# Moving the sixth convolution piece (second half of q) of each DeltaNet head from the previous head's second half into the head's own first half

A Trainium2 kernel in raw Bass, reviewed for correctness before it was run.

## The reference

~~~python
import jax, jax.numpy as jnp
from jax import lax
import numpy as np
D_MODEL = 1024
BATCH = 1
SEQ = 1024
DEPTH = 2
RET_HEADS = 4
RET_DK = 128
RET_DV = 256
RET_CHUNK = 128
RET_QK_W = RET_HEADS * RET_DK
RET_V_W = RET_HEADS * RET_DV
DN_HEADS = 8
DN_DK = 128
DN_DV = 128
DN_CHUNK = 64
DN_QK_W = DN_HEADS * DN_DK
DN_V_W = DN_HEADS * DN_DV
CONV_K = 4
CONV_W = 2 * DN_QK_W + DN_V_W
ROPE_BASE = 10000.0
EPS = 1e-6
SPLITS = (RET_QK_W, RET_QK_W, RET_V_W, RET_V_W,
          DN_QK_W, DN_QK_W, DN_V_W, DN_V_W, DN_HEADS, DN_HEADS,
          D_MODEL, D_MODEL)
IN_W = sum(SPLITS)
kernel_name = "hybrid_retention_gated_deltanet_parallel"
def _split_points():
    pts, acc = [], 0
    for s in SPLITS[:-1]:
        acc += s
        pts.append(acc)
    return pts
def rmsnorm(x, g):
    xf = x.astype(jnp.float32)
    y = xf * lax.rsqrt(jnp.mean(xf * xf, axis=-1, keepdims=True) + EPS) * g.astype(jnp.float32)
    return y.astype(x.dtype)
def rope(x, pos):
    half = x.shape[-1] // 2
    inv_freq = jnp.power(ROPE_BASE, -jnp.arange(half, dtype=jnp.float32) / half)
    ang = pos.astype(jnp.float32)[:, None] * inv_freq[None, :]
    cos = jnp.cos(ang)[None, :, None, :]
    sin = jnp.sin(ang)[None, :, None, :]
    x1, x2 = x[..., :half], x[..., half:]
    return jnp.concatenate([x1 * cos - x2 * sin, x2 * cos + x1 * sin], axis=-1)
def l2norm(x):
    return x * lax.rsqrt(jnp.sum(x * x, axis=-1, keepdims=True) + EPS)
def causal_conv(x, w):
    c = x.shape[-1]
    return lax.conv_general_dilated(x, w[:, None, :].astype(x.dtype), window_strides=(1,),
                                    padding=[(CONV_K - 1, 0)],
                                    dimension_numbers=('NWC', 'WIO', 'NWC'),
                                    feature_group_count=c)
def retention(q, k, v):
    B, S, H, DK = q.shape
    DV = v.shape[-1]
    C = RET_CHUNK
    N = S // C
    log_g = jnp.log1p(-jnp.power(2.0, -5.0 - jnp.arange(H, dtype=jnp.float32)))
    idx = jnp.arange(C, dtype=jnp.float32)
    rel = idx[:, None] - idx[None, :]
    intra = jnp.where(rel[None] >= 0,
                      jnp.exp(jnp.maximum(rel, 0.0)[None] * log_g[:, None, None]), 0.0)
    q = q.reshape(B, N, C, H, DK)
    k = k.reshape(B, N, C, H, DK)
    v = v.reshape(B, N, C, H, DV)
    scores = jnp.einsum('bnihd,bnjhd->bnhij', q, k) * intra
    inner = jnp.einsum('bnhij,bnjhe->bnihe', scores, v)
    k_dec = k * jnp.exp((C - 1 - idx)[:, None] * log_g[None, :])[:, :, None]
    kv = jnp.einsum('bnjhd,bnjhe->nbhde', k_dec, v)
    chunk_decay = jnp.exp(C * log_g)[:, None, None]
    def step(state, kv_n):
        return state * chunk_decay + kv_n, state
    _, state_start = lax.scan(step, jnp.zeros((B, H, DK, DV), jnp.float32), kv)
    q_dec = q * jnp.exp((idx + 1.0)[:, None] * log_g[None, :])[:, :, None]
    cross = jnp.einsum('bnihd,nbhde->bnihe', q_dec, state_start)
    return (inner + cross).reshape(B, S, H, DV)
def gated_deltanet(q, k, v, beta, g):
    B, S, H, DK = q.shape
    DV = v.shape[-1]
    C = DN_CHUNK
    N = S // C
    to_chunks = lambda t: t.transpose(0, 2, 1, 3).reshape(B, H, N, C, t.shape[-1])
    q, k, v = to_chunks(q), to_chunks(k), to_chunks(v)
    beta = beta.transpose(0, 2, 1).reshape(B, H, N, C)
    gc = jnp.cumsum(g.transpose(0, 2, 1).reshape(B, H, N, C), axis=-1)
    idx = jnp.arange(C)
    causal = idx[:, None] >= idx[None, :]
    strict = idx[:, None] > idx[None, :]
    diff = gc[..., :, None] - gc[..., None, :]
    decay = jnp.exp(jnp.where(causal, diff, -jnp.inf))
    k_beta = k * beta[..., None]
    L = jnp.where(strict, jnp.einsum('bhncd,bhnjd->bhncj', k_beta, k) * decay, 0.0)
    a = L + jnp.eye(C, dtype=jnp.float32)
    rhs = jnp.concatenate([v * beta[..., None], k_beta * jnp.exp(gc)[..., None]], axis=-1)
    sol = lax.linalg.triangular_solve(a, rhs, left_side=True, lower=True)
    u, w = sol[..., :DV], sol[..., DV:]
    attn = jnp.einsum('bhncd,bhnjd->bhncj', q, k) * decay
    q_dec = q * jnp.exp(gc)[..., None]
    g_last = gc[..., -1]
    k_dec = k * jnp.exp(g_last[..., None] - gc)[..., None]
    front = lambda t: jnp.moveaxis(t, 2, 0)
    xs = (front(q_dec), front(k_dec), front(u), front(w), front(attn), front(g_last))
    def step(state, inp):
        q_n, k_n, u_n, w_n, attn_n, gl = inp
        v_new = u_n - jnp.einsum('bhcd,bhde->bhce', w_n, state)
        o = jnp.einsum('bhcd,bhde->bhce', q_n, state) + jnp.einsum('bhcj,bhje->bhce', attn_n, v_new)
        state = state * jnp.exp(gl)[..., None, None] + jnp.einsum('bhcd,bhce->bhde', k_n, v_new)
        return state, o
    _, o = lax.scan(step, jnp.zeros((B, H, DK, DV), jnp.float32), xs)
    return o.transpose(1, 0, 3, 2, 4).reshape(B, S, H, DV)
def hybrid_layer(x, norm_g, w_in, conv_w, a_log, dt_bias, dn_g, w_up_r, w_up_d, w_o):
    B, S, _ = x.shape
    f32 = jnp.float32
    h = rmsnorm(x, norm_g)
    proj = h @ w_in
    (rq, rk, rv, rz, dq, dk, dv, dz, db, da, gr, gd) = jnp.split(proj, _split_points(), axis=-1)
    pos = jnp.arange(S)
    rq = rope(rq.reshape(B, S, RET_HEADS, RET_DK).astype(f32), pos)
    rk = rope(rk.reshape(B, S, RET_HEADS, RET_DK).astype(f32), pos) * (RET_DK ** -0.5)
    rv = rv.reshape(B, S, RET_HEADS, RET_DV).astype(f32)
    o_r = retention(rq, rk, rv)
    mu = jnp.mean(o_r, axis=-1, keepdims=True)
    var = jnp.mean(jnp.square(o_r - mu), axis=-1, keepdims=True)
    o_r = ((o_r - mu) * lax.rsqrt(var + EPS)).reshape(B, S, RET_V_W).astype(x.dtype)
    o_r = o_r * jax.nn.silu(rz)
    qkv = jax.nn.silu(causal_conv(jnp.concatenate([dq, dk, dv], axis=-1), conv_w))
    dq, dk, dv = jnp.split(qkv, [DN_QK_W, 2 * DN_QK_W], axis=-1)
    dq = l2norm(dq.reshape(B, S, DN_HEADS, DN_DK).astype(f32)) * (DN_DK ** -0.5)
    dk = l2norm(dk.reshape(B, S, DN_HEADS, DN_DK).astype(f32))
    dv = dv.reshape(B, S, DN_HEADS, DN_DV).astype(f32)
    beta = jax.nn.sigmoid(db.astype(f32))
    g = -jnp.exp(a_log.astype(f32)) * jax.nn.softplus(da.astype(f32) + dt_bias.astype(f32))
    o_d = gated_deltanet(dq, dk, dv, beta, g)
    o_d = o_d * lax.rsqrt(jnp.mean(o_d * o_d, axis=-1, keepdims=True) + EPS) * dn_g.astype(f32)
    o_d = o_d.reshape(B, S, DN_V_W).astype(x.dtype) * jax.nn.silu(dz)
    y = jax.nn.sigmoid(gr) * (o_r @ w_up_r) + jax.nn.sigmoid(gd) * (o_d @ w_up_d)
    return x + y @ w_o
def setup_inputs(seed: int = 0) -> dict:
    key = jax.random.key(seed)
    ks = jax.random.split(key, 12)
    f32 = jnp.float32
    x = jax.random.normal(ks[0], (BATCH, SEQ, D_MODEL), f32)
    norm_gain = 1.0 + 0.02 * jax.random.normal(ks[1], (DEPTH, D_MODEL), f32)
    w_in = jax.random.normal(ks[2], (DEPTH, D_MODEL, IN_W), f32) * D_MODEL ** -0.5
    conv_w = jax.random.normal(ks[3], (DEPTH, CONV_K, CONV_W), f32) * CONV_K ** -0.5
    a_log = jnp.log(jax.random.uniform(ks[4], (DEPTH, DN_HEADS), f32, 1.0, 16.0))
    dt = jnp.exp(jax.random.uniform(ks[5], (DEPTH, DN_HEADS), f32, np.log(1e-3), np.log(1e-1)))
    dt_bias = dt + jnp.log(-jnp.expm1(-dt))
    dn_norm_gain = 1.0 + 0.02 * jax.random.normal(ks[6], (DEPTH, DN_DV), f32)
    w_up_ret = jax.random.normal(ks[7], (DEPTH, RET_V_W, D_MODEL), f32) * RET_V_W ** -0.5
    w_up_dn = jax.random.normal(ks[8], (DEPTH, DN_V_W, D_MODEL), f32) * DN_V_W ** -0.5
    w_out = jax.random.normal(ks[9], (DEPTH, D_MODEL, D_MODEL), f32) * D_MODEL ** -0.5
    final_gain = 1.0 + 0.02 * jax.random.normal(ks[10], (D_MODEL,), f32)
    return {"x": x, "norm_gain": norm_gain, "w_in": w_in, "conv_w": conv_w, "a_log": a_log,
            "dt_bias": dt_bias, "dn_norm_gain": dn_norm_gain, "w_up_ret": w_up_ret,
            "w_up_dn": w_up_dn, "w_out": w_out, "final_gain": final_gain}
def reference(x, norm_gain, w_in, conv_w, a_log, dt_bias, dn_norm_gain, w_up_ret, w_up_dn,
              w_out, final_gain):
    for l in range(DEPTH):
        x = hybrid_layer(x, norm_gain[l], w_in[l], conv_w[l], a_log[l], dt_bias[l],
                         dn_norm_gain[l], w_up_ret[l], w_up_dn[l], w_out[l])
    return rmsnorm(x, final_gain)
_drawn_inputs = setup_inputs
def setup_inputs(seed=0):
    import zlib
    import numpy as np
    out = dict(_drawn_inputs(seed))
    spreads = {}
    factors = {'dn_norm_gain': 6.295, 'final_gain': 2.92}
    for name, (base, spread) in spreads.items():
        noise = np.random.default_rng([zlib.crc32(name.encode()), seed]).standard_normal(out[name].shape)
        drawn = base * np.exp(spread * noise) if base else spread * noise
        out[name] = __import__('jax').numpy.asarray(drawn.astype(out[name].dtype))
    for name, factor in factors.items():
        out[name] = (out[name] * factor).astype(out[name].dtype)
    return out
~~~

## The kernel before

This version passed the check below.

Parts that the change does not touch are left out, as marked.

~~~python
from contextlib import ExitStack
import numpy as np
import concourse.bass as bass
from concourse import mybir
F32 = mybir.dt.float32
F32R = mybir.dt.float32r
ALU = mybir.AluOpType
ACT = mybir.ActivationFunctionType
P = 128
D_MODEL, SEQ, DEPTH = 1024, 1024, 2
KT = D_MODEL // P
HALF = 512
NHALF = SEQ // HALF
CPH = HALF // P
NCH = SEQ // P
RH, RDV = 4, 256
DH = 8
DK = 128
TAPS = 4
EPS = 1e-6
IN_W = 9232
RQ0, RK0, RV0, RZ0 = 0, 512, 1024, 2048
DQ0, DK0, DV0, DZ0 = 3072, 4096, 5120, 6144
BA0, GR0, GD0 = 7168, 7184, 8208
LEVELS = [2, 4, 8, 16, 32, 64]
BLK_BA, BLK_KVQ0, BLK_HEADS = 0, 2, 5
BLK_UPD = BLK_HEADS + 6 * DH - 3
BLK_RET = BLK_UPD + KT
BLK_UPR = BLK_RET + 6 * RH
BLK_OUT = BLK_UPR + KT
NBLK = BLK_OUT + KT
C_ID, C_UP, C_NEG, C_M1, C_LV, C_ONE = 0, P, 2 * P, 3 * P, 4 * P, 10 * P
C_ALL = 11 * P
ROW_CONV, ROW_NG, ROW_DN, ROW_FG = 0, 96, 104, 105
ROWS = 113
ARENA = 21056
class Signal:
    def __init__(self, handle, per):
        self.sem, self.per = handle, per
    def after(self, t, k):
        return t * self.per + (self.per + k)
def constants():
    i = np.arange(P)
    row, col = i[:, None], i[None, :]
    parts = [row == col, row <= col, np.where(col >= row, 0.0, -1e30), -1.0 * ((col == row + 1) & (row % 2 == 0))]
    for s in LEVELS:
        parts.append((row // (2 * s) == col // (2 * s)) & (row % (2 * s) >= s) & (col % (2 * s) < s))
    parts.append(np.ones((P, P)))
    masks = np.concatenate([np.asarray(p, np.float32) for p in parts], 1)
    half = DK // 2
    inv = np.power(np.float32(10000.0), -np.arange(half, dtype=np.float32) / np.float32(half)).astype(np.float32)
    ang = (np.arange(SEQ, dtype=np.float32)[:, None] * inv[None, :]).astype(np.float32).T
    cos, sin = np.cos(ang), np.sin(ang)
    rope = np.stack([np.concatenate([cos, cos]), np.concatenate([-sin, sin])], 1).astype(np.float32)
    ret = np.zeros((RH, P, 2 * P + 2), np.float64)
    for h in range(RH):
        lg = np.log1p(-(2.0 ** (-5 - h)))
        ret[h, :, 0:P] = np.where(col >= row, np.exp(np.maximum(col - row, 0) * lg), 0) * DK ** -0.5
        ret[h, :, P:2 * P] = np.exp((col + 1.0) * lg)
        ret[h, :, 2 * P] = np.exp((P - 1 - i) * lg) * DK ** -0.5
        ret[h, :, 2 * P + 1] = np.exp(P * lg)
    return {"masks": masks, "rope": rope.reshape(P, 2 * SEQ), "ret": ret.astype(np.float32)}
def deltanet_schedule(hf, fills):
    s = [("tokens",), 7, ("khat_back",), 2, ("grams",), 3, ("x_first",), 1]
    for n in range(len(LEVELS)):
        s += [("inv_y", n), 1, ("inv_xt", n), 1]
        if n < len(LEVELS) - 1:
            s += [("inv_x", n), 1]
    s += [("w",), 2]
    for c in range(CPH):
        s += [("v_new", c), 1, ("state_out", c), 1]
    s += [7, ("o_back",)]
    steps, left = [], fills
    for x in s:
        if isinstance(x, int):
            x = min(x, left)
            left -= x
            if x:
                steps.append(("fill", x))
        else:
            steps.append(x)
    if left:
        steps.insert(len(steps) - 1, ("fill", left))
    out, pieces, waiting = [], 0, []
    def spread(n):
        silus = []
        while waiting and n > 0:
            x = waiting.pop(0)
            out.append(x)
            if x[0] == "tanh":
                silus.append(("silu", x[1]))
            else:
                n -= 1
        waiting[:0] = silus
    for n, x in enumerate(steps):
        out.append(x)
        if x[0] == "fill":
            if ("o_back",) in steps[n + 1:n + 3]:
                spread(6)
            for i in range(pieces // KT, (pieces + x[1]) // KT):
                out.append(("evac", i))
                if i % 2 == 0:
                    waiting.insert(0, ("split", i // 2))
                if hf == 0 and i < 2:
                    waiting.append(("z_silu", i))
                if hf == 1:
                    waiting += [("conv", i, k) for k in range(TAPS)] + [("tanh", i)]
            pieces += x[1]
        else:
            spread(2 if x[0] in ("inv_x", "x_first") else 1)
    while waiting:
        spread(1)
    return out
def build(nc, x, norm_gain, w_in, conv_w, a_log, dt_bias, dn_gain, w_up_ret, w_up_dn, w_out, final_gain,
          masks, rope, ret, out):
    ctx = ExitStack()
    with ctx:
        def sb(name, shape, dt=F32):
            return ctx.enter_context(nc.sbuf_tensor(name, shape, dt))
        def signal(name, per):
            s = Signal(ctx.enter_context(nc.semaphore(name)), per)
            signals.append(s)
            return s
        def plain(name):
            return ctx.enter_context(nc.semaphore(name))
        signals = []
        act_hi = sb("act_hi", [P, KT, SEQ], F32R)
        act_lo = sb("act_lo", [P, KT, SEQ], F32R)
        o_all = sb("o_all", [P, KT, SEQ])
        w_raw = sb("w_raw", [P, KT, P])
        w_hi = sb("w_hi", [P, 2, KT, P], F32R)
        w_lo = sb("w_lo", [P, 2, KT, P], F32R)
        mk = sb("mk", [P, C_ALL])
        cols = sb("cols", [P, P])
        small = sb("small", [P, 4, DH, NCH])
        g_tok = sb("g_tok", [P, NCH, DH])
        abias = sb("abias", [P, 3, DH])
        dngh = sb("dngh", [P, 1])
        negh = sb("negh", [P, 16])
        arena_at = -(-nc.sbuf_base // 32) * 32
        arena = sb("arena", [P, ARENA])
        ident, upper, ones = mk[:, C_ID:C_ID + P], mk[:, C_UP:C_UP + P], mk[:, C_ONE:C_ONE + P]
        ident2 = ident.unsqueeze(1).to_broadcast([P, 2, P])
        X_BANKS, Y_BANKS, XT_BANKS = (2, 3), (0, 4), (1, 5)
        def paired(banks, c):
            return wk[banks[c // 2]][:, (c % 2) * P:(c % 2 + 1) * P]
        def pair_of(banks, c):
            return wk[banks[c // 2]][:, 0:2 * P].rearrange("p (c t) -> p c t", c=2)
        def pair(n, c):
            return 2 * n + c // 2 + 1
        def bcast4(ap):
            return ap.unsqueeze(1).to_broadcast([P, CPH, P])
        place = {"at": 0}
        def plan():
            place["at"] = 0
        def ar(name, shape, dt=F32):
            n = int(np.prod(shape[1:]))
# ... lines 158 to 160 left out
            if dt is F32:
# ... lines 162 to 164 left out
                if len(shape) == 4:
                    v = v.rearrange("p (a b c) -> p a b c", a=shape[1], b=shape[2])
                return v
            return nc.alloc_sbuf_tensor_at(name, shape, dt, offset=arena_at + 4 * a)
        plan()
        raw = ar("raw", [P, 2, SEQ + 4])
# ... lines 171 to 226 left out
        dense_ps = ctx.enter_context(nc.psum_tensor("dense_ps", [P, 2, HALF], F32))
        wk = [ctx.enter_context(nc.psum_tensor(f"work{n}", [P, HALF], F32)) for n in range(6)]
        def chunks(bank):
            return wk[bank][:, :].rearrange("p (c t) -> p c t", c=CPH)
        x_dram = nc.dram_tensor("x_scratch", [KT, P, SEQ], F32)
        gate_dram = nc.dram_tensor("gate_scratch", [2, KT, P, SEQ], F32)
        y_dram = nc.dram_tensor("y_scratch", [KT, P, SEQ], F32)
        row_dram = nc.dram_tensor("row_scratch", [2, DH, SEQ], F32)
# ... lines 235 to 314 left out
        def w_src(t, what, col=0):
            return what[t, :, bass.ds(col, P)].rearrange("(k p) n -> p k n", p=P)
        @block.sync
        def _(eng):
# ... lines 319 to 418 left out
        def _(eng):
            def turn(bank, blocks, cols_each=P):
                for c, src in enumerate(blocks):
                    mm = eng.transpose(wk[bank][:, c * P:(c + 1) * P], src, ident)
                return mm
            def dense_pieces(g, slot, hi, lo, inc=1, ready=None):
                for b in range(NHALF):
                    seg = slice(b * HALF, (b + 1) * HALF)
                    for k in range(KT):
                        if k == 0:
                            if b == 0:
                                eng.wait_ge(w_lo_ok.sem, w_lo_ok.after(g, 1))
                            eng.wait_ge(dense_free[b].sem, dense_free[b].after(g, 0))
                        if ready is not None and b == 0:
                            eng.wait_ge(*ready(k))
                        eng.matmul(dense_ps[:, b, :], w_hi[:, slot, k, :], hi[:, k, seg],
# ... lines 435 to 463 left out
            with eng.Fori(0, DEPTH) as lay:
# ... lines 465 to 482 left out
                for a in range(2):
                    for c in range(NCH):
                        if a and c == 0:
                            eng.wait_ge(b_rows.sem, b_rows.after(l, 1))
                        mm = eng.transpose(wk[c // 4][0:DH, (c % 4) * P:(c % 4 + 1) * P],
# ... lines 488 to 491 left out
                def delta_head(h, last):
# ... lines 493 to 499 left out
                    for hf in range(NHALF):
                        fills = stream(hf)
                        seg = slice(hf * HALF, (hf + 1) * HALF)
                        def ch(ap, c):
                            return ap[:, hf * HALF + c * P:hf * HALF + (c + 1) * P]
                        for step in deltanet_schedule(hf, 16 * (3 if hf == 0 or not last else 0)):
                            what = step[0]
                            if what == "fill":
                                for _ in range(step[1]):
                                    next(fills)
                            elif what == "tokens":
# ... lines 511 to 513 left out
                                turn(4, [ch(kqv[:, 2, :], c) for c in range(CPH)]).then_inc(tok_ps.sem, 1)
                            elif what == "khat_back":
                                eng.wait_ge(kh_ok.sem, kh_ok.after(t, hf + 1))
                                turn(2, [kh[:, c, :] for c in range(CPH)]).then_inc(khb_ps.sem, 1)
                            elif what == "grams":
# ... lines 519 to 525 left out
                                mm.then_inc(gram_ps.sem, 1)
                            elif what in ("x_first", "inv_x"):
                                i = 0 if what == "x_first" else step[1] + 1
                                for c in range(CPH):
                                    if c % 2 == 0:
# ... lines 531 to 534 left out
                            elif what == "inv_y":
                                i = step[1]
                                if i == 0:
                                    eng.wait_ge(lT_ok.sem, lT_ok.after(t, hf + 1))
# ... lines 539 to 546 left out
                            elif what == "inv_xt":
                                i = step[1]
                                if i == 0:
                                    eng.wait_ge(ob_ok.sem, ob_ok.after(t, hf))
# ... lines 551 to 564 left out
                            elif what == "v_new":
                                c = step[1]
                                cc = CPH * hf + c
                                bank = wk[4][:, (c % 2) * P:(c % 2 + 1) * P]
# ... lines 569 to 578 left out
                            elif what == "state_out":
                                c = step[1]
                                cc = CPH * hf + c
                                eng.wait_ge(vn_ok.sem, vn_ok.after(t, cc + 1))
# ... lines 583 to 603 left out
                with eng.Fori(0, RH) as h:
# ... lines 605 to 608 left out
                    for hf in range(NHALF):
                        def ch(ap, c):
                            return ap[:, hf * HALF + c * P:hf * HALF + (c + 1) * P]
                        eng.wait_ge(rpart.sem, rpart.after(t, 4))
                        eng.wait_ge(rv_ok.sem, rv_ok.after(t, 4))
# ... lines 614 to 660 left out
        def _(eng):
# ... lines 662 to 671 left out
            with eng.Fori(0, DEPTH) as lay:
# ... lines 673 to 697 left out
                eng.activation(small[:, 3, :, :], sp[:, 2, :].rearrange("p (h c) -> p h c", h=DH), ACT.Exp)\
                   .then_inc(b_act.sem, 1)
                def raw_evac(g, t, first, b, buf):
                    eng.wait_ge(dense_ok[b].sem, dense_ok[b].after(g, 1))
                    eng.wait_ge(conv_s.sem, conv_s.after(t, 8 if first == 4 else 0))
                    eng.activation(raw[:, buf, 3 + b * HALF:3 + (b + 1) * HALF], dense_ps[:, b, :], ACT.Copy)\
                       .then_inc(raw_ok.sem, 1)
                    eng.wait_ge(raw_ok.sem, raw_ok.after(t, first + b + 1))
                    eng.sem_inc(dense_free[b].sem, 1)
                def kqv_tanh(t, j, b):
                    i = 2 * j + b
                    eng.wait_ge(conv_s.sem, conv_s.after(t, 4 * (i + 1)))
                    eng.wait_ge(kqv_ok.sem, kqv_ok.after(t, i - 1))
                    eng.wait_ge(sz_ok.sem, sz_ok.after(t, 0))
                    eng.activation(th[:, b, :], acc[:, b, :], ACT.Tanh, scale=0.5).then_inc(th_ok.sem, 1)
                t0r = eng.snap(l * DH)
                for j, buf in ((0, 0), (1, 1), (2, 0)):
                    for b in range(NHALF):
                        raw_evac(n + BLK_KVQ0 + j, t0r, 2 * j, b, buf)
                        if (j, b) != (2, 1):
                            kqv_tanh(t0r, j, b)
                def delta_head(h, last):
                    t = eng.snap(l * DH + h)
                    m = eng.snap(n + h * 6)
                    def finish_half(hf, i):
                        j, b = i // 2, i % 2
                        g = m + (BLK_HEADS + 3 * hf + j)
                        if hf == 0:
                            eng.wait_ge(dense_ok[b].sem, dense_ok[b].after(g, 1))
                            if j == 0:
                                eng.wait_ge(sz_ok.sem, sz_ok.after(t, 0))
                                eng.wait_ge(kqv_ok.sem, kqv_ok.after(t, 6))
                                eng.activation(th[:, b, :], dense_ps[:, b, :], ACT.Tanh, scale=0.5)\
                                   .then_inc(th_ok.sem, 1)
                            else:
                                eng.wait_ge(gt_st[b].sem, gt_st[b].after(t, 16 * (j - 1)))
                                eng.activation(gate_t[:, b, :], dense_ps[:, b, :], ACT.Tanh, scale=0.5)\
                                   .then_inc(gt_ok.sem, 1)
                                eng.wait_ge(gt_ok.sem, gt_ok.after(t, 2 * (j - 1) + b + 1))
                                eng.sem_inc(dense_free[b].sem, 1)
                                eng.dma_start(gate_dram[j - 1, bass.ds(h, 1), :, b * HALF:(b + 1) * HALF]
                                              .rearrange("k p t -> p (k t)"), gate_t[:, b, :])\
                                   .then_inc(gt_st[b].sem, 16)
                        else:
                            raw_evac(g, t + 1, 2 * j, b, (0, 1, 0)[j])
                    for hf in range(NHALF):
                        for step in deltanet_schedule(hf, 16 * (3 if hf == 0 or not last else 0)):
                            what = step[0]
                            if what == "evac":
                                finish_half(hf, step[1])
                            elif what == "tanh":
                                kqv_tanh(t + 1, step[1] // 2, step[1] % 2)
                            elif what == "tokens":
                                eng.wait_ge(sqr_ok.sem, sqr_ok.after(t, 2 * hf))
                                for a in range(2):
                                    eng.wait_ge(kq_ps.sem, kq_ps.after(t, 2 * hf + a + 1))
                                    eng.activation(sq[:, a, :], wk[3 * a][:, :], ACT.Square).then_inc(sq_ok.sem, 1)
                                eng.wait_ge(row_in[0].sem, row_in[0].after(t, 16 * hf + 16))
                                eng.wait_ge(st_ok.sem, st_ok.after(t, CPH * hf))
                                eng.wait_ge(qd_ok.sem, qd_ok.after(t, hf))
                                eng.activation(egc.rearrange("p c t -> p (c t)"), gcb, ACT.Exp).then_inc(egc_ok.sem, 1)
                                eng.wait_ge(dif_ok.sem, dif_ok.after(t, 2 * hf + 2))
                                eng.wait_ge(aT_ok.sem, aT_ok.after(t, hf))
                                eng.activation(dec, t0, ACT.Exp).then_inc(dec_ok.sem, 1)
                            elif what == "khat_back":
                                eng.wait_ge(khb_ps.sem, khb_ps.after(t, hf + 1))
                                eng.activation(khT, chunks(2), ACT.Copy).then_inc(khT_ok.sem, 1)
                            elif what in ("x_first", "inv_x"):
                                i = 0 if what == "x_first" else step[1] + 1
                                if i == 0:
                                    eng.wait_ge(og_s.sem, og_s.after(t, 4 * hf))
                                for c in (0, 2):
                                    eng.wait_ge(x_ps.sem, x_ps.after(t, pair(6 * hf + i, c)))
                                    eng.activation(xx[:, c:c + 2, :], pair_of(X_BANKS, c), ACT.Copy)\
                                       .then_inc(x_ok.sem, 1)
                            elif what == "w":
                                eng.wait_ge(w_ps.sem, w_ps.after(t, hf + 1))
                                eng.activation(nw, chunks(3), ACT.Copy, scale=-1.0).then_inc(nw_ok.sem, 1)
                            elif what == "state_out" and step[1] == CPH - 1:
                                eng.wait_ge(o_ps.sem, o_ps.after(t, CPH * hf + CPH))
                                eng.activation(xx, chunks(1), ACT.Square).then_inc(osq_ok.sem, 1)
                kqv_tanh(t0r, 2, 1)
                with eng.Fori(0, DH - 1) as h:
                    delta_head(h, False)
                delta_head(DH - 1, True)
                def merge_streams(a):
                    if a == 0:
                        for b in range(NHALF):
                            eng.wait_ge(gt_st[b].sem, gt_st[b].after(l * DH + DH - 1, 32))
                        eng.wait_ge(ob_ok.sem, ob_ok.after(l * DH + DH - 1, 2))
                    else:
                        for b in range(NHALF):
                            eng.wait_ge(y_st[b].sem, y_st[b].after(l * KT + KT - 1, 16))
                        eng.wait_ge(rob_ok.sem, rob_ok.after(l * RH + RH - 1, 4))
                    for j in range(KT):
                        g = l * (2 * KT) + (a * KT + j)
                        for b in range(NHALF):
                            seg = slice(b * HALF, (b + 1) * HALF)
                            eng.wait_ge(yg_ok.sem, yg_ok.after(g, b - 1))
                            eng.dma_start(gy[:, b, :], gate_dram[a, j, :, seg]).then_inc(g_in[b].sem, 16)
                            if a:
                                eng.wait_ge(yf_ok.sem, yf_ok.after(l * KT + j, b - 1))
                                eng.dma_start(y1[:, b, :], y_dram[j, :, seg]).then_inc(y_in[b].sem, 16)
                        if a == 0:
                            for b in range(NHALF):
                                eng.wait_ge(yg_ok.sem, yg_ok.after(g, b + 1))
                                eng.dma_start(y_dram[j, :, b * HALF:(b + 1) * HALF], y1[:, b, :])\
                                   .then_inc(y_st[b].sem, 16)
                merge_streams(0)
                for b in range(NHALF):
                    eng.wait_ge(y_st[b].sem, y_st[b].after(l * KT + KT - 1, 16))
                eng.dma_start(rope_t, rope.rearrange("p (a t) -> p a t", a=2)).then_inc(rope_in.sem, 16)
                with eng.Fori(0, RH) as h:
                    t = eng.snap(l * RH + h)
                    m = eng.snap(n + h * 6)
                    for j in range(2):
                        for b in range(NHALF):
                            eng.wait_ge(dense_ok[b].sem, dense_ok[b].after(m + BLK_RET + j, 1))
                            eng.wait_ge(rrot.sem, rrot.after(t, 4 * j + 2 * b - 2))
                            for s in range(2):
                                eng.activation(swap[64 * s:64 * s + 64, b, :],
                                               dense_ps[64 - 64 * s:128 - 64 * s, b, :], ACT.Copy)\
                                   .then_inc(swap_ok.sem, 1)
                    for e in range(2):
                        for b in range(NHALF):
                            eng.wait_ge(dense_ok[b].sem, dense_ok[b].after(m + BLK_RET + 2 + e, 1))
                            eng.wait_ge(rtok_ps.sem, rtok_ps.after(t, 0))
                            eng.activation(rvT[:, e, b * HALF:(b + 1) * HALF], dense_ps[:, b, :], ACT.Copy)\
                               .then_inc(rv_ok.sem, 1)
# ... lines 827 to 856 left out
        def _(eng):
# ... lines 858 to 890 left out
            with eng.Fori(0, DEPTH) as lay:
# ... lines 892 to 916 left out
                                         op0=ALU.mult, op1=ALU.mult).then_inc(b_dve.sem, 1)
                eng.wait_ge(b_act.sem, b_act.after(l, 5))
                eng.tensor_scalar(small[:, 0, :, :], sp[:, 3, :].rearrange("p (h c) -> p h c", h=DH), 0.5, 0.5,
                                  ALU.mult, ALU.add).then_inc(b_dve.sem, 2)
                eng.wait_ge(b_act.sem, b_act.after(l, 7))
                eng.wait_ge(b_dve.sem, b_dve.after(l, 6))
                eng.tensor_tensor(small[:, 2, :, :], small[:, 0, :, :],
                                  sp[:, 0, :].rearrange("p (h c) -> p h c", h=DH), ALU.mult).then_inc(b_dve.sem, 1)
                eng.tensor_tensor(sp[:, 2, :].rearrange("p (h c) -> p h c", h=DH),
                                  wk[4][:, 64:128].rearrange("p (c h) -> p h c", h=DH), small[:, 1, :, :],
                                  ALU.subtract).then_inc(b_dve.sem, 1)
                for a in range(2):
                    eng.wait_ge(b_rowps.sem, b_rowps.after(l, a + 1))
                    eng.tensor_copy(rows8[:, a, 0:HALF], wk[0][0:DH, :])
                    eng.tensor_copy(rows8[:, a, HALF:SEQ], wk[1][0:DH, :]).then_inc(b_rows.sem, 1)
                def conv(t, h, j, b, buf, taps=range(TAPS)):
                    i = 2 * j + b
                    which = (1, 2, 0)[j]
                    slot = (0, 2, 1)[j]
                    if 0 in taps:
                        eng.wait_ge(raw_ok.sem, raw_ok.after(t, i + 1))
                        eng.wait_ge(kqv_ok.sem, kqv_ok.after(t, i - 1))
                    for k in taps:
                        src = raw[:, buf, k + b * HALF:k + (b + 1) * HALF]
                        wcol = cols[:, bass.ds(ROW_CONV + 24 * k + 8 * which + h, 1)]
                        if k == 0:
                            eng.tensor_scalar(acc[:, b, :], src, wcol, None, ALU.mult).then_inc(conv_s.sem, 1)
                        else:
                            eng.wait_ge(conv_s.sem, conv_s.after(t, 4 * i + k))
                            eng.scalar_tensor_tensor(out=acc[:, b, :], in0=src, scalar=wcol, in1=acc[:, b, :],
                                                     op0=ALU.mult, op1=ALU.add).then_inc(conv_s.sem, 1)
                def silu(t, j, b):
                    i = 2 * j + b
                    slot = (0, 2, 1)[j]
                    eng.wait_ge(th_ok.sem, th_ok.after(t, i + 1))
                    if j != 2:
                        eng.wait_ge(tok_ps.sem, tok_ps.after(t, 0))
                    else:
                        eng.wait_ge(gram_ps.sem, gram_ps.after(t, 0))
                        eng.wait_ge(qd_ok.sem, qd_ok.after(t, 0))
                    eng.scalar_tensor_tensor(out=kqv[:, slot, b * HALF:(b + 1) * HALF], in0=th[:, b, :], scalar=1.0,
                                             in1=acc[:, b, :], op0=ALU.add, op1=ALU.mult).then_inc(kqv_ok.sem, 1)
                t0r = eng.snap(l * DH)
                for j, buf in ((0, 0), (1, 1), (2, 0)):
                    for b in range(NHALF):
                        if b == 0 and j < 2:
                            split_w(n + BLK_KVQ0 + j + 2, j % 2)
                        conv(t0r, 0, j, b, buf)
                        silu(t0r, j, b)
                def delta_head(h, last):
                    t = eng.snap(l * DH + h)
                    m = eng.snap(n + h * 6)
                    eng.wait_ge(b_act.sem, b_act.after(l, 8))
                    eng.wait_ge(kw_ok.sem, kw_ok.after(t, 0))
                    eng.wait_ge(kd_ok.sem, kd_ok.after(t, 0))
                    eng.tensor_copy(hs, small[:, :, bass.ds(h, 1), :].rearrange("p a h c -> p a (h c)"))\
                       .then_inc(hs_ok.sem, 1)
                    def z_silu(b):
                                eng.wait_ge(th_ok.sem, th_ok.after(t, 6 + b + 1))
                                eng.wait_ge(ob_ok.sem, ob_ok.after(t, 0))
                                eng.scalar_tensor_tensor(out=sz[:, b * HALF:(b + 1) * HALF], in0=th[:, b, :],
                                                         scalar=1.0, in1=dense_ps[:, b, :], op0=ALU.add,
                                                         op1=ALU.mult).then_inc(sz_ok.sem, 1)
                                eng.wait_ge(sz_ok.sem, sz_ok.after(t, b + 1))
                                eng.sem_inc(dense_free[b].sem, 1)
                    for hf in range(NHALF):
                        cs = slice(CPH * hf, CPH * hf + CPH)
                        def per_token(ap):
                            return ap.unsqueeze(2).to_broadcast([P, CPH, P])
                        for step in deltanet_schedule(hf, 16 * (3 if hf == 0 or not last else 0)):
                            what = step[0]
                            if what == "split":
                                idx = BLK_HEADS + 3 * hf + step[1] + 1
                                split_w(m + idx, idx % 2)
                            elif what == "z_silu":
                                z_silu(step[1])
                            elif what == "conv":
                                j, b = step[1] // 2, step[1] % 2
                                conv(t + 1, h + 1, j, b, (0, 1, 0)[j], (step[2],))
                            elif what == "silu":
                                silu(t + 1, step[1] // 2, step[1] % 2)
                            elif what == "tokens":
                                def row_norms(a):
                                    eng.wait_ge(sq_ok.sem, sq_ok.after(t, 2 * hf + a + 1))
                                    part = slice(CPH * a, CPH * a + CPH)
                                    eng.tensor_reduce(ssum[:, part], sq[:, a, :].rearrange("p (c t) -> p c t", c=CPH),
                                                      mybir.AxisListType.X, ALU.add).then_inc(sqr_ok.sem, 1)
                                    eng.wait_ge(sqr_ok.sem, sqr_ok.after(t, 2 * hf + a + 1))
                                    eng.tensor_scalar(nrm[:, 2 * hf, part], ssum[:, part], 0.25, EPS, ALU.mult,
                                                      ALU.add).then_inc(nrm_s.sem, 1)
                                row_norms(0)
                                eng.wait_ge(tok_ps.sem, tok_ps.after(t, hf + 1))
                                if hf == 0:
                                    eng.wait_ge(hs_ok.sem, hs_ok.after(t, 1))
                                eng.scalar_tensor_tensor(out=vb, in0=chunks(4), scalar=0.5,
                                                         in1=per_token(hs[:, 0, cs]), op0=ALU.mult, op1=ALU.mult)\
                                   .then_inc(vb_ok.sem, 1)
                                eng.wait_ge(nrm_p.sem, nrm_p.after(t, 2 * hf + 1))
                                eng.scalar_tensor_tensor(out=kh, in0=chunks(0), scalar=0.5,
                                                         in1=per_token(nrm[:, 2 * hf + 1, 0:CPH]), op0=ALU.mult, op1=ALU.mult)\
                                   .then_inc(kh_ok.sem, 1)
                                row_norms(1)
                            elif what == "grams":
                                eng.wait_ge(gram_ps.sem, gram_ps.after(t, hf + 1))
                                eng.wait_ge(decb_ok.sem, decb_ok.after(t, hf + 1))
                                eng.wait_ge(dm_ok.sem, dm_ok.after(t, hf + 1))
                                for c in (0, 2):
                                    cp = slice(c, c + 2)
                                    eng.tensor_tensor(t0[:, cp, :], chunks(5)[:, cp, :], yy[:, cp, :], ALU.mult)\
                                       .then_inc(l1_ok.sem, 1)
                                    eng.wait_ge(l1_ok.sem, l1_ok.after(t, pair(hf, c)))
                                    eng.tensor_tensor(xT[:, cp, :], t0[:, cp, :], ident2, ALU.add).then_inc(xT_ok.sem, 1)
                                eng.tensor_tensor(lT, chunks(5), decb, ALU.mult).then_inc(lT_ok.sem, 1)
                                eng.tensor_tensor(aT, chunks(4), dec, ALU.mult).then_inc(aT_ok.sem, 1)
                            elif what == "inv_y":
                                i = step[1]
                                level = mk[:, C_LV + i * P:C_LV + (i + 1) * P].unsqueeze(1).to_broadcast([P, 2, P])
                                for c in (0, 2):
                                    eng.wait_ge(y_ps.sem, y_ps.after(t, pair(6 * hf + i, c)))
                                    eng.tensor_tensor(yy[:, c:c + 2, :], pair_of(Y_BANKS, c), level, ALU.mult)\
                                       .then_inc(y_ok.sem, 1)
                            elif what == "inv_xt":
                                i = step[1]
                                for c in (0, 2):
                                    cp = slice(c, c + 2)
                                    eng.wait_ge(xt_ps.sem, xt_ps.after(t, pair(6 * hf + i, c)))
                                    eng.tensor_tensor(xT[:, cp, :], xT[:, cp, :], pair_of(XT_BANKS, c), ALU.subtract)\
                                       .then_inc(xT_ok.sem, 1)
                            elif what == "v_new":
                                c = step[1]
                                cc = CPH * hf + c
                                eng.wait_ge(vn_ps.sem, vn_ps.after(t, cc + 1))
                                eng.tensor_copy(vn[:, c % 2, :], wk[4][:, (c % 2) * P:(c % 2 + 1) * P])\
                                   .then_inc(vn_ok.sem, 1)
                            elif what == "state_out":
                                c = step[1]
                                cc = CPH * hf + c
                                eng.wait_ge(st_ps.sem, st_ps.after(t, cc + 1))
# ... lines 1055 to 1217 left out
        def _(eng):
# ... lines 1219 to 1224 left out
            with eng.Fori(0, DEPTH) as lay:
# ... lines 1226 to 1235 left out
                def delta_head(h, last):
                    t = eng.snap(l * DH + h)
                    m = eng.snap(n + h * 6)
                    for hf in range(NHALF):
                        cs = slice(CPH * hf, CPH * hf + CPH)
                        def per_token(ap):
                            return ap.unsqueeze(2).to_broadcast([P, CPH, P])
                        gcb3 = gcb.rearrange("p (c t) -> p c t", c=CPH)
                        for step in deltanet_schedule(hf, 16 * (3 if hf == 0 or not last else 0)):
                            what = step[0]
                            if what == "split":
                                idx = BLK_HEADS + 3 * hf + step[1] + 1
                                split_w(m + idx, idx % 2)
                            elif what == "tokens":
# ... lines 1250 to 1280 left out
                                eng.tensor_tensor(kd, kh, per_token(hs[:, 3, cs]), ALU.mult).then_inc(kd_ok.sem, 1)
                            elif what == "state_out" and step[1] == CPH - 1:
                                eng.wait_ge(og_s.sem, og_s.after(t, 4 * hf + 4))
                                eng.tensor_tensor(og[:, 4, :], og[:, 3, :], negh[:, 0:CPH], ALU.pow).then_inc(og_p.sem, 1)
# ... lines 1285 to 1314 left out
_INS = ["x", "norm_gain", "w_in", "conv_w", "a_log", "dt_bias", "dn_norm_gain", "w_up_ret", "w_up_dn", "w_out",
        "final_gain"]
def kernel(**inputs):
# ... lines 1318 to 1323 left out
    for name, a in given.items():
        arrays[f"in_{name}"] = a
        args.append(nc.dram_tensor(f"in_{name}", a.shape, mybir.dt.from_np(a.dtype), kind="ExternalInput").ap())
    out = nc.dram_tensor("out_0", [1, SEQ, D_MODEL], F32, kind="ExternalOutput").ap()
    build(nc, *args, out)
    r = run_bass_kernel_spmd(nc, [arrays], core_ids=[0])
    return r.results[0]["out_0"]
~~~

## The change

The second half of q is not needed until a head's second half, so its four convolution taps, tanh and silu can run in the head's own first half. The change seeds the `hf == 0` schedule with `taps(5)` and drops piece 5 from both the `hf == 1` list and the prologue. It also moves piece 4 ahead of the weight split and lets `khat_back` carry two items. This evens out the VectorE load and shortens the tail at each head boundary and before the first head.

~~~diff
--- before.py
+++ after.py
@@ -80,19 +80,22 @@
         else:
             steps.append(x)
     if left:
         steps.insert(len(steps) - 1, ("fill", left))
-    out, pieces, waiting = [], 0, []
+    def taps(i):
+        return [("conv", i, k) for k in range(TAPS)] + [("tanh", i)]
+    out, pieces, waiting = [], 0, taps(5) if hf == 0 else []
     def spread(n):
+        nonlocal waiting
         silus = []
         while waiting and n > 0:
             x = waiting.pop(0)
             out.append(x)
             if x[0] == "tanh":
                 silus.append(("silu", x[1]))
             else:
                 n -= 1
-        waiting[:0] = silus
+        waiting = silus + waiting
     for n, x in enumerate(steps):
         out.append(x)
         if x[0] == "fill":
             if ("o_back",) in steps[n + 1:n + 3]:
@@ -102,13 +105,16 @@
                 if i % 2 == 0:
                     waiting.insert(0, ("split", i // 2))
                 if hf == 0 and i < 2:
                     waiting.append(("z_silu", i))
-                if hf == 1:
-                    waiting += [("conv", i, k) for k in range(TAPS)] + [("tanh", i)]
+                if hf == 1 and i < 5:
+                    if i == 4:
+                        waiting = taps(i) + waiting
+                    else:
+                        waiting += taps(i)
             pieces += x[1]
         else:
-            spread(2 if x[0] in ("inv_x", "x_first") else 1)
+            spread(2 if x[0] in ("inv_x", "x_first", "khat_back") else 1)
     while waiting:
         spread(1)
     return out
 def build(nc, x, norm_gain, w_in, conv_w, a_log, dt_bias, dn_gain, w_up_ret, w_up_dn, w_out, final_gain,
@@ -745,9 +751,9 @@
                             what = step[0]
                             if what == "evac":
                                 finish_half(hf, step[1])
                             elif what == "tanh":
-                                kqv_tanh(t + 1, step[1] // 2, step[1] % 2)
+                                kqv_tanh(t if hf == 0 else t + 1, step[1] // 2, step[1] % 2)
                             elif what == "tokens":
                                 eng.wait_ge(sqr_ok.sem, sqr_ok.after(t, 2 * hf))
                                 for a in range(2):
                                     eng.wait_ge(kq_ps.sem, kq_ps.after(t, 2 * hf + a + 1))
@@ -775,9 +781,8 @@
                                 eng.activation(nw, chunks(3), ACT.Copy, scale=-1.0).then_inc(nw_ok.sem, 1)
                             elif what == "state_out" and step[1] == CPH - 1:
                                 eng.wait_ge(o_ps.sem, o_ps.after(t, CPH * hf + CPH))
                                 eng.activation(xx, chunks(1), ACT.Square).then_inc(osq_ok.sem, 1)
-                kqv_tanh(t0r, 2, 1)
                 with eng.Fori(0, DH - 1) as h:
                     delta_head(h, False)
                 delta_head(DH - 1, True)
                 def merge_streams(a):
@@ -960,10 +965,11 @@
                 for j, buf in ((0, 0), (1, 1), (2, 0)):
                     for b in range(NHALF):
                         if b == 0 and j < 2:
                             split_w(n + BLK_KVQ0 + j + 2, j % 2)
-                        conv(t0r, 0, j, b, buf)
-                        silu(t0r, j, b)
+                        if (j, b) != (2, 1):
+                            conv(t0r, 0, j, b, buf)
+                            silu(t0r, j, b)
                 def delta_head(h, last):
                     t = eng.snap(l * DH + h)
                     m = eng.snap(n + h * 6)
                     eng.wait_ge(b_act.sem, b_act.after(l, 8))
@@ -991,11 +997,11 @@
                             elif what == "z_silu":
                                 z_silu(step[1])
                             elif what == "conv":
                                 j, b = step[1] // 2, step[1] % 2
-                                conv(t + 1, h + 1, j, b, (0, 1, 0)[j], (step[2],))
+                                conv(t if hf == 0 else t + 1, h if hf == 0 else h + 1, j, b, (0, 1, 0)[j], (step[2],))
                             elif what == "silu":
-                                silu(t + 1, step[1] // 2, step[1] % 2)
+                                silu(t if hf == 0 else t + 1, step[1] // 2, step[1] % 2)
                             elif what == "tokens":
                                 def row_norms(a):
                                     eng.wait_ge(sq_ok.sem, sq_ok.after(t, 2 * hf + a + 1))
                                     part = slice(CPH * a, CPH * a + CPH)
~~~

## The check

The check is the build for the chip, then a run in the instruction-level simulator with its race detector on. The run must end, and the outputs must be finite and agree with the reference within bounds. The ways it can end:

A. it passes
B. a data race: two accesses to the same memory (SBUF, PSUM or DRAM) that nothing orders, a PSUM bank conflict among them
C. a semaphore race: a wait that different increments can meet, or an increment or clear that is not ordered with a wait and can change what the wait sees
D. deadlock or hang: instructions wait on each other for ever, whether the build finds the cycle, the simulator stops, or the run times out
E. NaN or inf turns up in an output or on the way
F. wrong values: finite, but they differ from the reference by more than the check allows
G. a read of memory that was never written or still holds another tile's data, or an access out of bounds
H. the build refuses the kernel: no space, an operand or instruction that the hardware rules do not allow, or a check of the builder such as low-precision accumulation
I. the chip stops the program with an error

## The review, before the run

**Schedule, hf = 1 (safe).** Fills sum to 47 plus one inserted, 48 in all. Evacuations 0 to 5 fall at pieces 9, 16, 24, 32, 40 and 48. When evacuation 4 arrives, `waiting` holds only `split2`, because `silu 3` was emitted at `state_out 2`. So `waiting = taps(i) + waiting` cannot put piece 4 ahead of unfinished piece 3. The `conv_s.after(t, 4 * i + k)` counts stay monotone.

**raw buffer (safe).** Piece 5 reads `raw[:, 0, ...]` in the next head's first half. The next writer is `raw_evac` with `first == 0`, which waits on `conv_s.after(t, 0)`. That covers all 24 taps of the previous head.

**acc (safe).** Tap 0 of piece 5 waits on `kqv_ok.after(t, 4)`. Silu 3, the last reader of `acc[:, 1, :]`, has then finished.

**Head indices (safe).** `t if hf == 0 else t + 1` and `h if hf == 0 else h + 1` match where each piece now runs. Totals per head remain 24 taps, 6 kqv tanhs and 6 silus.

**Schedule, hf = 0 (least trusted).** The list starts as `[c50, c51, c52, c53, tanh5]`.
- `tokens` spreads one item: c50.
- Fill 7 brings pieces to 7, with no evacuation.
- `khat_back` spreads two: c51, c52.
- Fill 2 brings pieces from 7 to 9, so `("evac", 0)` is emitted now. `waiting` becomes `[split0, c53, tanh5, z_silu0]`.
- `grams` spreads one: split0.
- `x_first` spreads two: c53, then tanh5 without charge, then z_silu0. Only afterwards does `waiting = silus + waiting` hold `silu5`, which goes out at `inv_y 0`.

ScalarE therefore meets evacuation 0 before tanh5. In `finish_half`, for `hf == 0` and `j == 0`, the unchanged code says `eng.wait_ge(kqv_ok.sem, kqv_ok.after(t, 6))` before it overwrites `th`. That wait needs all six silus of this same head.

For head 0, with six increments per head and the one-head offset in `after`, the wait asks for 12. The prologue now skips `(2, 1)`, so the semaphore stands at 6 + 5 = 11. The missing increment is silu5, which waits on `th_ok.after(t, 6)`. In this order the sixth tanh is evacuation 0's own, and tanh5 sits behind evacuation 0 in the same ScalarE stream. The stream is in order, so ScalarE waits on itself through VectorE.

VectorE has a second inversion. `z_silu0` precedes `silu5` and waits on `th_ok.after(t, 7)`, which needs the tanh in evacuation 0. That tanh is itself waiting for `silu5`. Moving tanh5 alone ahead of the evacuation would not break the cycle.

The earlier version was sound because piece 5's silu finished in the prologue or in the previous head's `hf == 1` tail. The wait for six was then already met at evacuation 0. No line of the diff relaxes it or drains piece 5 before evacuation 0.

TensorE follows. `dense_free[0]` for the z block comes from `z_silu(0)`, so the dense stream stops when it next needs that PSUM half. The hidden TensorE wait at `tokens` could stall even earlier if it also asks for all six silus.

**What could fail earlier.** Up to where VectorE stops only c50 to c53 are new. They have `raw_ok.after(t, 6)`, the `kqv_ok` wait and the tap chain in front of them, so no race is expected first. Beyond the starting offset, only VectorE increments `kqv_ok` and only ScalarE increments `th_ok`, so no ambiguous increment is expected. Shapes, dtypes and arithmetic are unchanged.

Chances: A 3%, B 1%, C 1%, D 93%, E 0%, F 1%, G 1%, H 0%, I 0%.

Forecast: D

## The result

The version deadlocked.

~~~text
DeadlockException: Deadlock detected!
simulate(): machine quiescent with 15 timeline(s) still parked — deadlock:
  core 0 I-1262: parked on DeviceAcquire { device: Engine { engine: PE, component: WAIT_STAGE }, role: OTHER, parts: DeviceParts { mask: 65535, mode: 0 } }
  core 0 I-1262: parked on SemWait { wait: SyncWait { sync_type: semaphore, id: 174, ant_name: Some("x_ready"), wait_mode: sem_ge_reg, wait_value: None, wait_reg: Some("PE_tmp_1259") }, receive_overhead_ns: 29 }
  core 0 I-1263: parked on DeviceAcquire { device: Engine { engine: PE, component: WAIT_STAGE }, role: OTHER, parts: DeviceParts { mask: 65535, mode: 0 } }
  core 0 I-1265: parked on DeviceAcquire { device: Engine { engine: PE, component: WAIT_STAGE }, role: OTHER, parts: DeviceParts { mask: 65535, mode: 0 } }
  core 0 I-374: parked on SemWait { wait: SyncWait { sync_type: semaphore, id: 118, ant_name: Some("w_lo_ready"), wait_mode: sem_ge_reg, wait_value: None, wait_reg: Some("SP_tmp_371") }, receive_overhead_ns: 0 }
  core 0 I-4826: parked on SemWait { wait: SyncWait { sync_type: semaphore, id: 142, ant_name: Some("kqv_ready"), wait_mode: sem_ge_reg, wait_value: None, wait_reg: Some("Activation_tmp_4823") }, receive_overhead_ns: 8 }
  core 0 I-6351: parked on SemWait { wait: SyncWait { sync_type: semaphore, id: 141, ant_name: Some("tanh_ready"), wait_mode: sem_ge_reg, wait_value: None, wait_reg: Some("DVE_tmp_6348") }, receive_overhead_ns: 11 }
  core 0 I-8622: parked on SemWait { wait: SyncWait { sync_type: semaphore, id: 117, ant_name: Some("w_hi_ready"), wait_mode: sem_ge_reg, wait_value: None, wait_reg: Some("Pool_tmp_8619") }, receive_overhead_ns: 35 }
  core 0 I-8624: parked on DeviceAcquire { device: Engine { engine: Pool, component: WAIT_STAGE }, role: OTHER, parts: DeviceParts { mask: 65535, mode: 0 } }
  core 0 I-9194: parked on DeviceAcquire { device: Engine { engine: Activation, component: WAIT_STAGE }, role: OTHER, parts: DeviceParts { mask: 65535, mode: 0 } }
  Core 0: ACT waits for DVE, DVE waits for ACT.
  The program has branches, so an instruction said to be still to come may never run.
  Core 0: ACT is stuck at I-4826 (Activation, kernel.py:736): kqv_ready (Sem142) is 11 and must be >= 12. DVE I-6132 (TensorScalarPtr, kernel.py:962) adds 1 on each pass of its loop, and DVE is stuck in that loop at I-6351; 11 more instructions would add to it.
[cut]
~~~

## The repair

A later version passed the same check. Against the failing version:

~~~diff
--- before.py
+++ after.py
@@ -107,19 +107,19 @@
                 if hf == 0 and i < 2:
                     waiting.append(("z_silu", i))
                 if hf == 1 and i < 5:
                     if i == 4:
                         waiting = taps(i) + waiting
                     else:
                         waiting += taps(i)
             pieces += x[1]
         else:
-            spread(2 if x[0] in ("inv_x", "x_first", "khat_back") else 1)
+            spread({"tokens": 2, "khat_back": 3, "x_first": 2, "inv_x": 2}.get(x[0], 1))
     while waiting:
         spread(1)
     return out
 def build(nc, x, norm_gain, w_in, conv_w, a_log, dt_bias, dn_gain, w_up_ret, w_up_dn, w_out, final_gain,
           masks, rope, ret, out):
     ctx = ExitStack()
     with ctx:
         def sb(name, shape, dt=F32):
             return ctx.enter_context(nc.sbuf_tensor(name, shape, dt))
@@ -726,19 +726,19 @@
                     t = eng.snap(l * DH + h)
                     m = eng.snap(n + h * 6)
                     def finish_half(hf, i):
                         j, b = i // 2, i % 2
                         g = m + (BLK_HEADS + 3 * hf + j)
                         if hf == 0:
                             eng.wait_ge(dense_ok[b].sem, dense_ok[b].after(g, 1))
                             if j == 0:
                                 eng.wait_ge(sz_ok.sem, sz_ok.after(t, 0))
-                                eng.wait_ge(kqv_ok.sem, kqv_ok.after(t, 6))
+                                eng.wait_ge(kqv_ok.sem, kqv_ok.after(t, 5 + b))
                                 eng.activation(th[:, b, :], dense_ps[:, b, :], ACT.Tanh, scale=0.5)\
                                    .then_inc(th_ok.sem, 1)
                             else:
                                 eng.wait_ge(gt_st[b].sem, gt_st[b].after(t, 16 * (j - 1)))
                                 eng.activation(gate_t[:, b, :], dense_ps[:, b, :], ACT.Tanh, scale=0.5)\
                                    .then_inc(gt_ok.sem, 1)
                                 eng.wait_ge(gt_ok.sem, gt_ok.after(t, 2 * (j - 1) + b + 1))
                                 eng.sem_inc(dense_free[b].sem, 1)
                                 eng.dma_start(gate_dram[j - 1, bass.ds(h, 1), :, b * HALF:(b + 1) * HALF]
~~~

## Which parts matter

Each of these was run through the same check:

- only the part of the repair at lines 116 to 116 (from `spread(2 if x[0] in ("inv_x", "x_first", "khat_back") else 1)`) of the failing version: passed the check
- only the part of the repair at lines 735 to 735 (from `eng.wait_ge(kqv_ok.sem, kqv_ok.after(t, 6))`) of the failing version: passed the check

## Why

The fault is an order inverted between two lists that one schedule drives. Piece 5 now starts the `hf == 0` schedule (`taps(5) if hf == 0 else []`). An unchanged wait in `finish_half` still demands that all six silus of the head are done before evacuation 0.

Trace `hf == 0`:
- `tokens` spreads one item, tap 0 of piece 5.
- After fill 7, `khat_back` spreads two, taps 1 and 2.
- Fill 2 takes the pieces from 7 to 9 and emits `("evac", 0)`. `waiting` is then split 0, tap 3, tanh 5, z_silu 0.
- `grams` takes split 0.
- `x_first` takes tap 3, tanh 5 at no charge, and z_silu 0. It then puts silu 5 at the head of the list.
- `inv_y` 0 takes silu 5.

ScalarE's code order is therefore evacuation 0, then tanh 5. VectorE's code order is tap 3, z_silu 0, silu 5.

Evacuation 0 waits on `kqv_ok.after(t, 6)`. With six per head, `t * self.per + (self.per + k)` at t = 0 is 12. The changed prologue skips `(2, 1)` and leaves five silus, so the count is 11. This is the tool's line "kqv_ready (Sem142) is 11 and must be >= 12".

The twelfth increment is silu 5. On VectorE it stands behind z_silu 0, which waits on `th_ok.after(t, 7)` and so needs both tanh 5 and the tanh of evacuation 0. On ScalarE the second is the stuck instruction and the first stands behind it. ScalarE waits for VectorE and VectorE for ScalarE.

VectorE's park on `tanh_ready` carries no value, but code order puts z_silu 0 first. TensorE's park on `x_ready` follows, because ScalarE's `x_first` copies come after evacuation 0.

The repair has two parts. Each passed alone, so either suffices.

**The spread counts.** With two items at `tokens` and three at `khat_back`, all four taps and tanh 5 are emitted before evacuation 0. At evacuation 0 `waiting` becomes split 0, silu 5, z_silu 0. ScalarE then meets tanh 5 before evacuation 0, and VectorE meets silu 5 before z_silu 0. The wait for six can be met.

**The wait.** `kqv_ok.after(t, 5 + b)` asks for five silus at b = 0 and six at b = 1. Evacuation 0 overwrites only `th[:, 0, :]`, whose last earlier reader is silu 4, so five is the true condition. Evacuation 1 overwrites `th[:, 1, :]`, read by silu 5, and still asks for six. At head 0 the count 11 meets 11.

Both are cures: one restores the order that the wait assumed, the other makes the wait match the buffer half it guards.

With the second part alone, the tanh of evacuation 0 runs before tanh 5 and raises `th_ok` to the value that silu 5 waits for. Tanh 5 is still covered there, because z_silu 0 comes earlier on VectorE and waits for 7. That version passed, but its safety rests on this order. With both parts the numbering is straight again.

The repair leaves alone the `hf == 1` edits, the `t if hf == 0 else t + 1` indices and the `waiting = silus + waiting` rewrite, and both single-part versions passed with them in place.

The evidence does not settle which left-out lines hold the `w_lo_ready` and `w_hi_ready` parks. They fit engines stalled downstream.

## On a chip

It would hang on a chip too: the two engines' own instruction streams wait on each other's semaphores, and every increment that could free either stands behind one of those waits. The Trainium skill's "PSUM — Partial Sum Buffer" states that the ScalarE and VectorE queues are strict FIFO, and its "Debugging Trainium Hangs" lists an unsatisfiable set of semaphore waits as a cause of hangs; no chip run is shown.

## The review in hindsight

The review was right. The deciding step was to lay the emitted list out for each engine and place "ScalarE therefore meets evacuation 0 before tanh5" against the unchanged `kqv_ok.after(t, 6)`, with 12 wanted and 11 reached; the tool printed the same two numbers.

The remark that "Moving tanh5 alone ahead of the evacuation would not break the cycle" also holds by code order, since z_silu 0 would still stand ahead of silu 5; no such version was run.

One side step was off. "the dense stream stops when it next needs that PSUM half" names `dense_free[0]` as what stops TensorE, but TensorE parked on `x_ready`. The printed code shows why: ScalarE's `x_first` copies, which raise `x_ok`, come after evacuation 0 and before the stream reaches piece 17, the first to reuse `dense_ps[:, 0, :]`. This did not affect the forecast.

The review could also have noted that the wait was wider than its hazard: evacuation 0 writes only `th[:, 0, :]`, which silu 5 never reads.

## What to carry to other kernels

When work moves from before a wait to after it in a shared schedule, search for every unchanged wait that counts that work, and list the emitted order for each engine separately. Compare the count that each wait demands with the increments that come before it in both streams. For a wait that guards one half of a double buffer, check whether its count also takes in readers of the other half; a wider count can turn a reordering into a cycle. If a reordering leaves one semaphore counting two kinds of event in a new order, check what each numbered wait now means.
